# A change to a kernel

A Trainium2 kernel in Tile. Each change is traced through the code before it is run; then its result is given, and at the end why.

## The inputs

From the reference program:

~~~python
D_MODEL = 1024
BATCH = 1
SEQ = 2048
DEPTH = 1
DEC_BATCH = 8
DEC_SEQ = 16
PAST_LEN = 128
CHUNK = 64
GDN_HEADS = 4
GDN_HEAD_DIM = 128
GDN_WIDTH = GDN_HEADS * GDN_HEAD_DIM
SC_WIDTH = D_MODEL - GDN_WIDTH
GDN_CONV = 4
SC_CONV = 3
D_FF = -(-8 * D_MODEL // (3 * 256)) * 256
EPS = 1e-6
OFF_QKV = 3 * GDN_WIDTH
OFF_Z = OFF_QKV + GDN_WIDTH
OFF_B = OFF_Z + GDN_HEADS
OFF_A = OFF_B + GDN_HEADS
OFF_SB = OFF_A + SC_WIDTH
OFF_SC = OFF_SB + SC_WIDTH
IN_DIM = OFF_SC + SC_WIDTH
kernel_name = 'hybrid_gdn_shortconv_stream_step'
_drawn_inputs = setup_inputs
def setup_inputs(seed: int = 0) -> dict:
    key = jax.random.key(seed)
    ks = jax.random.split(key, 24)
    f32 = jnp.float32
    def nrm(k, shape, scale):
        return jax.random.normal(k, shape, f32) * scale
    def gain(k, shape):
        return 1.0 + 0.02 * jax.random.normal(k, shape, f32)
    dt = jnp.exp(jax.random.uniform(ks[9], (DEPTH, GDN_HEADS), f32, np.log(1e-3), np.log(1e-1)))
    return {
        'x_prompt': nrm(ks[0], (BATCH, SEQ, D_MODEL), 1.0),
        'x_sample': nrm(ks[1], (DEC_BATCH, DEC_SEQ, D_MODEL), 1.0),
        'cache_gdn_conv': nrm(ks[2], (DEPTH, DEC_BATCH, GDN_CONV - 1, 3 * GDN_WIDTH), 1.0),
        'state_gdn': nrm(ks[3], (DEPTH, DEC_BATCH, GDN_HEADS, GDN_HEAD_DIM, GDN_HEAD_DIM), 0.05),
        'cache_sc_conv': nrm(ks[4], (DEPTH, DEC_BATCH, SC_CONV - 1, SC_WIDTH), 1.0),
        'norm_mix_pre': gain(ks[5], (DEPTH, D_MODEL)),
        'w_in': nrm(ks[6], (DEPTH, D_MODEL, IN_DIM), D_MODEL ** -0.5),
        'conv_qkv_w': nrm(ks[7], (DEPTH, GDN_CONV, 3 * GDN_WIDTH), GDN_CONV ** -0.5),
        'a_log': jnp.log(jax.random.uniform(ks[8], (DEPTH, GDN_HEADS), f32, 1.0, 16.0)),
        'dt_bias': dt + jnp.log(-jnp.expm1(-dt)),
        'gdn_norm_w': gain(ks[10], (DEPTH, GDN_HEAD_DIM)),
        'conv_sc_w': nrm(ks[11], (DEPTH, SC_CONV, SC_WIDTH), SC_CONV ** -0.5),
        'w_o': nrm(ks[12], (DEPTH, D_MODEL, D_MODEL), D_MODEL ** -0.5),
        'norm_mix_post': gain(ks[13], (DEPTH, D_MODEL)),
        'norm_ffn_pre': gain(ks[14], (DEPTH, D_MODEL)),
        'w_gate': nrm(ks[15], (DEPTH, D_MODEL, D_FF), D_MODEL ** -0.5),
        'w_up': nrm(ks[16], (DEPTH, D_MODEL, D_FF), D_MODEL ** -0.5),
        'w_down': nrm(ks[17], (DEPTH, D_FF, D_MODEL), D_FF ** -0.5),
        'norm_ffn_post': gain(ks[18], (DEPTH, D_MODEL)),
    }
def setup_inputs(seed=0):
    import zlib
    import numpy as np
    out = dict(_drawn_inputs(seed))
    spreads = {}
    factors = {'gdn_norm_w': 5.744, 'norm_mix_post': 3.327, 'norm_ffn_pre': 3.429, 'norm_ffn_post': 5.037}
    for name, (base, spread) in spreads.items():
        noise = np.random.default_rng([zlib.crc32(name.encode()), seed]).standard_normal(out[name].shape)
        drawn = base * np.exp(spread * noise) if base else spread * noise
        out[name] = __import__('jax').numpy.asarray(drawn.astype(out[name].dtype))
    for name, factor in factors.items():
        out[name] = (out[name] * factor).astype(out[name].dtype)
    return out
~~~

## The kernel

This version passes the check below. Parts that the changes do not touch are left out, as marked.

~~~python
from contextlib import ExitStack
import numpy as np
import concourse.bass as bass
import concourse.tile as tile
from concourse import mybir
from concourse._compat import with_exitstack
F32 = mybir.dt.float32
F32R = mybir.dt.float32r
BF16 = mybir.dt.bfloat16
AF = mybir.ActivationFunctionType
ALU = mybir.AluOpType
PSUM = bass.MemoryType.PSUM
DRAM = bass.MemoryType.DRAM
P = 128
D = 1024
KD = D // P
H = 4
DFF = 2816
NF = DFF // P
NT = 17
SAMPLE = 16
NS = 8
LS = 16
EPS = 1e-6
NEG = -1.0e30
GROUPS = [[0, 1, 2], [3, 4, 5, 6], [7, 8, 9, 10], [11, 12, 16], [13, 14, 15]]
PLACE = {t: (gi, i) for gi, g in enumerate(GROUPS) for i, t in enumerate(g)}
MAXT = max(len(g) for g in GROUPS)
W1 = MAXT * P
WF = max(W1, 2 * P + NS * (LS + 3))
RAWG = -1
AX = mybir.AxisListType
# ... lines 33 to 40 stand in the diff
NPD, NPT, NPG = 3, 2, 2
NR, NKV, NACC = 3, 2, 3
XKB = 4
NHX = 2
NWB = 12
NDA = 6
NDR = 4
NWE = 4
NSP = 2
NDQ = 12
NDW = 21
FGROUPS = [list(range(0, 6)), list(range(6, 12)), list(range(12, 17))]
FPLACE = {t: (gi, i) for gi, g in enumerate(FGROUPS) for i, t in enumerate(g)}
FCHUNKS = [range(0, 4), range(4, 8), range(8, 12), range(12, 16), range(16, 22)]
FCH = {f: (ch, kk) for ch, c in enumerate(FCHUNKS) for kk, f in enumerate(c)}
CONSTS = {"ident": (0, 128), "ones": (128, 256), "tri_p": (256, 384), "tri_s": (384, 512),
          "blk_s": (512, 640), "smask": (640, 648), "neg_p": (648, 776), "neg_s": (776, 904)}
NCONST = 1416
def shape_constants():
    c = np.zeros((P, NCONST), np.float32)
    i = np.arange(P)
    c[:, 0:128] = np.eye(P)
    c[:, 128:256] = 1.0
    c[:, 256:384] = i[:, None] <= i[None, :]
    same = (i[:, None] // LS) == (i[None, :] // LS)
    c[:, 384:512] = same & (i[:, None] <= i[None, :])
    c[:, 512:640] = same
    c[:, 648:776] = np.where(c[:, 256:384] > 0, 0.0, NEG)
    c[:, 776:904] = np.where(c[:, 384:512] > 0, 0.0, NEG)
    c[:, 640:648] = (i[:, None] // LS) == np.arange(NS)[None, :]
    e = np.arange(512)[None, :]
    c[:, 904:1416] = e // 16 == 2 * (e % 16) + i[:, None] // 16 % 2
    return c
@with_exitstack
def kernel_body(
    ctx: ExitStack,
    tc: tile.TileContext,
    x,
    xT,
    xs0,
    w_in,
    w_ba,
    w_o,
    w_gu,
    w_dn,
    conv_w,
    sc_w,
    cache_c,
    cache_s,
    state,
    vecs,
    rows_,
    gates,
    gsc,
    consts,
    y,
    conv_p,
    sc_p,
    state_p,
    conv_s,
    sc_s,
    state_s,
):
    nc = tc.nc
    V, A, G, T = nc.vector, nc.scalar, nc.gpsimd, nc.tensor
# ... lines 106 to 115 left out
    x2d = [dram.tile([P, D], F32, name=f"x2d{t}") for t in range(NT)]
# ... lines 117 to 130 left out
    def rstd(small, ss, n, scale, eps, tag):
        m = small.tile([P, n], F32, tag=tag[0] + "m", name=tag + "m")
        V.tensor_scalar(out=m, in0=ss, scalar1=scale, scalar2=eps, op0=ALU.mult, op1=ALU.add)
        r = small.tile([P, n], F32, tag=tag + "r", name=tag + "r")
        G.tensor_tensor(out=r, in0=m, in1=neghalf[:, :n], op=ALU.pow)
        return r
# ... lines 137 to 140 left out
    ps_o, ps_a = ExitStack(), ExitStack()
    ps_p = ctx.enter_context(ExitStack())
    with ExitStack() as ph:
# ... lines 144 to 147 left out
        small = ph.enter_context(tc.tile_pool(name="small", bufs=2))
# ... lines 149 to 162 left out
        inner = ph.enter_context(ExitStack())
# ... lines 164 to 167 left out
        cp = inner.enter_context(tc.tile_pool(name="cp", bufs=2))
# ... lines 169 to 184 left out
        def split(xk, k, c, hi, lo):
# ... lines 186 to 188 left out
            V.scalar_tensor_tensor(l[:, :c], xk[:, :c], g_pre[:, k:k + 1],
                                   h[:, :c].bitcast(F32), op0=ALU.mult, op1=ALU.subtract)
            hi.append(h)
            lo.append(l)
        def x_rows_load(tiles, i, nx):
            if not i:
                nx["ss"] = small.tile([P, 2 * MAXT], F32, tag="xss", name="xss")
            nx["xt"] = []
            for q in range(2):
                xt = cp.tile([P, W1], F32, tag="x", name="xt")
                with tc.issue_after(wloads[-1].ins):
                    nc.sync.dma_start(out=xt, in_=x[tiles[i], :, q * 512:(q + 1) * 512])
                nx["xt"].append(xt)
        def x_rows(i, nx):
            for q, xt in enumerate(nx["xt"]):
                acc = nx["ss"][:, q * MAXT + i:q * MAXT + i + 1]
                with tc.issue_after(mark["A"].ins):
                    A.activation(xt, xt, AF.Square, accum_out=acc)
        def x_spread(tiles, nx):
            n = len(tiles)
            ss = nx["ss"]
            V.tensor_add(ss[:, :n], ss[:, :n], ss[:, MAXT:MAXT + n])
            nx["rb"] = spread(rstd(small, ss[:, :n], n, 1.0 / D, EPS, "x"), n)
            nx["hi"], nx["lo"], nx["xk"] = [], [], []
        def x_load(tiles, k, nx):
            c, (gi, _) = len(tiles) * P, PLACE[tiles[0]]
            xk = xbuf() if k < KD - 2 else cp.tile([P, W1], F32, tag="x", name="xt")
            o = sum(len(g) for g in GROUPS[:gi]) * P
            with tc.issue_after(wloads[-1].ins):
                nc.sync.dma_start(out=xk[:, :c], in_=xT[k, :, o:o + c])
            nx["xk"].append(xk)
        def x_norm(tiles, k, nx):
            c, xk = len(tiles) * P, nx["xk"][k]
            with tc.issue_after(mark["V"].ins):
# ... lines 223 to 227 left out
        def weights(j, gi):
# ... lines 229 to 231 left out
            if not (gi <= late or (gi == RAWG and j % 2)):
                wloads.append(nc.sync.dma_start(out=w2.bitcast(F32), in_=wsplit[j]))
                while stores:
                    stores.pop()()
# ... lines 236 to 243 left out
            wloads.append(wload)
            while stores:
                stores.pop()()
            if gi == late:
                stores.append(lambda: nc.sync.dma_start(out=wsplit[j], in_=w2.bitcast(F32)))
# ... lines 249 to 251 left out
        def fetch():
            if order:
                j, gi = order.pop(0)
                pending.append((j, *weights(j, gi)))
# ... lines 256 to 260 left out
        def taps(acc, raw, w, n):
            for d in range(n - 1):
                r = V.scalar_tensor_tensor(acc, raw(d), w[:, d:d + 1], acc, op0=ALU.mult, op1=ALU.add)
# ... lines 264 to 271 left out
        def conv_qkv(tiles, ci, ps, dst, rb):
# ... lines 273 to 276 left out
            acc = cp.tile([P, WF], F32, tag="acc", name="acc", bufs=NACC)
# ... lines 278 to 288 left out
            if rb is None and npr == n:
                A.activation(acc[:, :f], ps[:, :f], AF.Copy, scale=w[:, 3:4])
            else:
                A.activation(acc[:, :f], R[:, 3:3 + f], AF.Copy, scale=w[:, 3:4])
            mark["V"] = taps(acc[:, :f], lambda d: R[:, d:d + f], w, 4)
            mark["A"] = A.activation(dst[:, :pc], acc[:, :pc], AF.Silu)
            if npr < n:
                A.activation(sl(dst[:, pc:c]), segments(acc, pc, 0, 3 + LS)[:, :, 3:], AF.Silu)
# ... lines 297 to 301 left out
        def sumsq(ps, n, ss, h):
            sq = cp.tile([P, W1], F32, tag="cs", name="sq")
            A.activation(sq[:, :n * P], ps[:, :n * P], AF.Square)
            V.tensor_reduce(out=ss[:, :4 * n].rearrange("p (t h) -> p h t", h=H)[:, h], in_=sq[:, :n * P].rearrange("p (t d) -> p t d", d=P),
                            axis=AX.X, op=ALU.add)
        def sm(nm, w=4 * MAXT):
            return small.tile([P, w], F32, tag=nm, name=nm)
        def finish_block(j, ps, g):
            tiles, n, rb = g["tiles"], g["n"], g["rb"]
            c = n * P
            pc = g["npr"] * P
            kind, h = BLOCKS[j]
            if kind == "k":
                o = gp.tile([P, W1], F32, tag="kT", name="kT", bufs=H)
                conv_qkv(tiles, 4 + h, ps, o, rb)
                g["kT"].append(o)
# ... lines 318 to 322 left out
            if kind == "q":
                o = gp.tile([P, W1], F32, tag="qT", name="qT", bufs=H)
                conv_qkv(tiles, h, ps, o, rb)
                g["qT"].append(o)
# ... lines 327 to 352 left out
            if kind == "H":
                cs = g["cs"]
                g["acc"] = acc = cp.tile([P, WF], F32, tag="acc", name="acc", bufs=NACC)
# ... lines 356 to 366 left out
                mark["A"] = A.activation(acc[:, :f], u[:, 2:2 + f], AF.Copy, scale=w[:, 2:3])
                mark["V"] = taps(acc[:, :f], lambda d: u[:, d:d + f], w, 3)
            if kind == "B":
                acc = g["acc"]
                last = h == 3 and g["gi"] + 1 == len(GROUPS)
                yo = wk.tile([P, W1], F32, tag="ye", name="yo") if last else cp.tile([P, W1], F32, tag="cs", name="yo")
                V.tensor_mul(yo[:, :pc], acc[:, :pc], ps[:, :pc])
                if pc < c:
                    V.tensor_mul(v(yo), segments(acc, pc, 0, 2 + LS)[:, :, 2:], v(ps))
                if rb is not None:
                    V.tensor_mul(yo[:, :c], yo[:, :c], rb[:, :c])
                if last:
                    last_stores.append((mixs[g["gi"]][:, h, :], yo[:, :c]))
# ... lines 380 to 395 left out
        def gate_rates(g):
# ... lines 397 to 408 left out
            V.scalar_tensor_tensor(ab[:, :m], yv[:, :m], -1.0, yv[:, :m], op0=ALU.mult, op1=ALU.max)
# ... lines 410 to 412 left out
            V.scalar_tensor_tensor(cr[:, :m], u[:, :m], -1.0, e[:, :m], op0=ALU.add, op1=ALU.subtract)
# ... lines 414 to 422 left out
        def gate_sums(g):
# ... lines 424 to 440 left out
            with tc.issue_after(A.activation(tl[:, :m], tl[:, :m], AF.Exp).ins):
# ... lines 442 to 458 left out
            grow = dram.tile([4 * MAXT, P], F32, name=f"grow{g['gi']}")
# ... lines 460 to 462 left out
        def decay_mask(g):
            dt, nG = g["dt"], g["nG"]
            with tc.issue_after(mark["V"].ins):
                for i, t in enumerate(g["tiles"]):
                    for h in range(H):
                        V.scalar_tensor_tensor(dt[:, i, h, :], dt[:, i, h, :], nG[:, 4 * i + h:4 * i + h + 1],
                                               neg_s if t == SAMPLE else neg_p, op0=ALU.add, op1=ALU.add)
# ... lines 470 to 473 left out
        def key_norms(g):
            m = 4 * g["n"]
            ssk, c2, rt = g["ssk"], sm("c2"), sm("rt")
            V.tensor_scalar_add(ssk[:, :m], ssk[:, :m], EPS)
# ... lines 478 to 525 left out
        def level_a(g):
# ... lines 527 to 531 left out
            for i in range(npr):
                for h in range(H):
                    q = (4 * i + h) * 32
                    for b in (0, 64):
                        r1, r2 = slice(b, b + 32), slice(b + 32, b + 64)
                        T.matmul(ps[r2, q:q + 32], AU[r1, i, h, r2], td[r1, i, h, :], start=True, stop=True)
# ... lines 538 to 544 left out
        def level_b(g):
            npr, ud, xs = g["npr"], g["ud"], g["xs"]
            ps = bank()
            for i in range(npr):
                for h in range(H):
                    q = (4 * i + h) * 32
                    for b in (0, 64):
                        r1, r2 = slice(b, b + 32), slice(b + 32, b + 64)
                        T.matmul(ps[r2, q:q + 32], ud[r2, i, h, :], xs[r2, i, h, 0:32], start=True, stop=True)
                        T.matmul(ps[r1, q:q + 32], xs[r2, i, h, 0:32], ud[r2, i, h, :], start=True, stop=True)
            p4 = lambda r: ps[r, 0:128 * npr].rearrange("p (t h c) -> p t h c", t=npr, h=H)
            for b in (0, 64):
                r1, r2 = slice(b, b + 32), slice(b + 32, b + 64)
                V.tensor_scalar_mul(U[r1, :npr, :, r2], p4(r1), -1.0)
                if b == 0:
                    V.tensor_scalar_mul(AU[r2, :npr, :, r1], p4(r2), -1.0)
# ... lines 561 to 583 left out
        def out_norm(g, i, o):
            sso = small.tile([P, H], F32, tag="sso", name="sso")
            for h in range(H):
                A.activation(junko, o[:, h, :], AF.Square, accum_out=sso[:, h:h + 1])
            e = small.tile([P, H], F32, tag="sqe", name="sqe")
            V.tensor_scalar(out=e, in0=g["ssq"][:, 4 * i:4 * i + 4], scalar1=EPS, scalar2=P * P * EPS, op0=ALU.add, op1=ALU.mult)
            V.tensor_add(e, e, sso)
            f = rstd(small, e, H, 1.0 / P, 0.0, "of")
            for h in range(H):
                A.activation(o[:, h], o[:, h], AF.Copy, scale=f[:, h:h + 1])
        def out_turn(g, i, o):
# ... lines 595 to 598 left out
            V.scalar_tensor_tensor(ot, h4(ps), g_hd, g["sz"][:, :, i * P:(i + 1) * P], op0=ALU.mult, op1=ALU.mult)
            if i + 1 < g["npr"] or g["gi"] + 1 < len(GROUPS):
                nc.scalar.dma_start(out=mixo[g["tiles"][i]], in_=ot)
            else:
                last_stores.append((mixo[g["tiles"][i]], ot))
# ... lines 604 to 608 left out
        def chunk(g, i):
# ... lines 610 to 615 left out
            for h in range(H):
                q = 4 * i + h
                V.scalar_tensor_tensor(r[:, h], ps[:, h * P:(h + 1) * P], g["neG"][:, q:q + 1], g["vt"][:, h, i],
                                       op0=ALU.mult, op1=ALU.add)
# ... lines 620 to 637 left out
            for h in range(H):
                V.scalar_tensor_tensor(Sn[:, h, :], S[:, h, :], g["eL"][:, 4 * i + h:4 * i + h + 1],
                                       ps[:, h * P:(h + 1) * P], op0=ALU.mult, op1=ALU.add)
# ... lines 641 to 650 left out
        def sample_start(g, i):
# ... lines 652 to 656 left out
            G.tensor_tensor(out=kl, in0=g["kt"][:, :, i, :], in1=bc(g["tl"][:, 4 * i:4 * i + 4]), op=ALU.mult)
# ... lines 658 to 660 left out
        def sample_head(g, i, h):
# ... lines 662 to 674 left out
            V.scalar_tensor_tensor(r[:, h, :], ps[:, :P], smp["neG"][:, h:h + 1], g["vt"][:, h, i, :],
                                   op0=ALU.mult, op1=ALU.add)
# ... lines 677 to 704 left out
        def plan(g, nx, events):
            gi, n, npr = g["gi"], g["n"], g["npr"]
            def at(t, f, *a):
                events.setdefault(t, []).append(lambda: f(*a))
# ... lines 709 to 713 left out
            rates, sums, decay, mask, norms, pairs, load, store, levels, chunks = PLAN[n if gi else 0]
# ... lines 715 to 755 left out
            else:
                at(64, ahead, g)
        def ahead(g):
# ... lines 759 to 771 left out
        region = ph.enter_context(ExitStack())
        region.enter_context(tc.manual_schedule(engines={mybir.EngineType.PE}))
        tiles = GROUPS[0]
# ... lines 775 to 779 left out
        for k in range(KD):
            raw = (U if k < 4 else AU)[:, k % 4].rearrange("p h c -> p (h c)")[:, :c]
            nc.sync.dma_start(out=raw, in_=xs0[k])
            raws.append(raw)
# ... lines 784 to 787 left out
        for k, raw in enumerate(raws):
# ... lines 789 to 793 left out
            else:
                A.activation(sq[:, :c], raw, AF.Square)
                sqs.append(sq)
# ... lines 797 to 800 left out
            matmuls(firsts[q], pending[q][1:], hi, lo, c, range(KD))
        psn = tbank()
        for k, sq in enumerate(sqs):
            for i in range(n):
                T.matmul(psn[:, 2 * i:2 * i + 1], sq[:, i * P:(i + 1) * P], ones[:, 0:1], start=(k == 0 and i == 0),
                         stop=(k == 3 and i == n - 1), skip_group_check=True)
        rx = rstd(small, psn[:, :2 * n].rearrange("p (t c) -> p t c", c=2)[:, :, 0], n, 1.0 / D, EPS, "x")
        started = mark["hi"].ins
        inputs = ExitStack()
        inputs.enter_context(tc.issue_after(started))
        late()
        cw = gp.tile([P, 12, 4], F32, name="cw")
        scw = gp.tile([P, 4, 3], F32, name="scw")
        nc.scalar.dma_start(out=cw, in_=conv_w)
        nc.scalar.dma_start(out=scw, in_=sc_w)
        cch = gp.tile([P, 12, NS, 3], F32, name="cch")
        sch = gp.tile([P, 4, NS, 2], F32, name="sch")
        nc.scalar.dma_start(out=cch, in_=cache_c)
        nc.scalar.dma_start(out=sch, in_=cache_s)
        hist = gp.tile([P, 12, 3], F32, name="hist")
        shist = gp.tile([P, 4, 2], F32, name="shist")
        G.memset(hist, 0.0)
        G.memset(shist, 0.0)
        al = gp.tile([P, 4], F32, name="al")
        nega = gp.tile([P, 4], F32, name="nega")
        nc.scalar.dma_start(out=al, in_=gates[0].partition_broadcast(P))
        A.activation(nega, al, AF.Exp)
        V.tensor_scalar_mul(nega, nega, -1.0)
        gsct = gp.tile([16, 1], F32, name="gsct")
        nc.scalar.dma_start(out=gsct, in_=gsc)
        gbia = gp.tile([16, 1], F32, name="gbia")
        V.memset(gbia, 0.0)
        nc.scalar.dma_start(out=gbia[4:8, :], in_=gates[1].unsqueeze(1))
        wba_r = gp.tile([P, KD, 8], F32, name="wba_r")
        nc.scalar.dma_start(out=wba_r, in_=w_ba)
        inputs.close()
        wba = gp.tile([P, KD, 16], F32R, name="wba")
        A.copy(wba[:, :, 0:8], wba_r)
        V.tensor_sub(wba[:, :, 8:16], wba_r, wba[:, :, 0:8].bitcast(F32))
        gps = gate_matmuls(hi, lo, n)
        rb = spread(rx, n)
        rb2 = small.tile([P, W1], F32, tag="rb2", name="rb2", bufs=1)
        V.tensor_mul(rb2[:, :c], rb[:, :c], rb[:, :c])
        G.memset(U, 0.0)
        events = {}
        for gi, tiles in enumerate(GROUPS):
            g = new_group(gi, hi, lo, rb)
            if gi == 0:
                g["rb2"] = rb2
            nx = {} if gi + 1 < len(GROUPS) else None
            plan(g, nx, events)
            c = len(tiles) * P
            for slot, j in enumerate(SEQS[gi > 0]):
                jj, *w = pending.pop(0)
                assert jj == j
                early = gi == 0 and slot < NPD
                ps = firsts[slot] if early else psd.tile([P, 512], F32, tag="d", name="dbank")
                for s, ks in enumerate((range(0, 3), range(3, 6), range(6, 8))):
                    if not early:
                        matmuls(ps, w, hi, lo, c, ks)
# ... lines 861 to 867 stand in the diff
                            gate_products(g, gps)
                    for f in events.pop(3 * slot + s, ()):
                        f()
            if nx is not None:
                next_rows(gi + 1, nx)
                hi, lo, rb = nx["hi"], nx["lo"], None
            events = {t - 3 * len(BLOCKS): f for t, f in events.items()}
            if SAMPLE in tiles:
                nc.scalar.dma_start(out=conv_s, in_=cch)
                nc.scalar.dma_start(out=sc_s, in_=sch)
        for t in sorted(events):
            for f in events[t]:
                f()
        region.close()
        nc.scalar.dma_start(out=state_p, in_=now["S"])
        nc.scalar.dma_start(out=conv_p, in_=hist)
        nc.scalar.dma_start(out=sc_p, in_=shist)
        inner.close()
        op = ps_o.enter_context(tc.tile_pool(name="op", bufs=1, reuse_waits="tile", side="right"))
        oa = ps_a.enter_context(tc.tile_pool(name="oa", bufs=1, reuse_waits="tile", side="right"))
        pft = ps_p.enter_context(tc.tile_pool(name="pft", bufs=3, space=PSUM, reuse_waits="tile"))
        gpost = op.tile([P, D], F32, name="gpost")
        ojunk = op.tile([P, 512], BF16, name="ojunk")
        spare = [op.tile([P, D], F32, tag="hx", name="hx"), op.tile([P, KD, P], F32, tag="ht", name="ht"),
                 oa.tile([P, KD, P], F32, tag="mr", name="mr")]
        wo = {k: [oa.tile([P, D], F32R, name=f"{nm}{k}") for nm in ("woh", "wol")] for k in reversed(range(KD))}
        woh, wol = ([wo[k][q] for k in range(KD)] for q in range(2))
        ready_m = []
        def mix_split(v):
            mh = oa.tile([P, KD // 2, P], F32R, tag="mh", name="mh", bufs=3)
            ml = oa.tile([P, KD // 2, P], F32R, tag="ml", name="ml", bufs=3)
            A.copy(mh, v)
            V.tensor_sub(ml, v, mh.bitcast(F32))
            return mh, ml
        for k in range(KD):
            wh, wl = wo[k]
            if k < len(early_w):
                for q, v in enumerate(early_w[k]):
                    a, b = (h4(w[:, 512 * q:512 * q + 512]) for w in (wh, wl))
                    A.copy(a, v)
                    V.tensor_sub(b, v, a.bitcast(F32))
            else:
                wr = op.tile([P, D], F32, tag="xo", name="wor", bufs=2)
                nc.sync.dma_start(out=wr, in_=w_o[k])
                A.copy(wh, wr)
                V.tensor_sub(wl, wr, wh.bitcast(F32))
            if k < 2:
                ready_m.append(mix_split(early_m[k]))
# ... lines 916 to 922 stand in the diff
                nc.sync.dma_start(out=mr[0], in_=mixo[t])
                gi, i = PLACE[t]
# ... lines 925 to 930 stand in the diff
                for j in range(4):
                    k = 4 * kh + j
                    for ci, (m_, w_) in enumerate(((mh, woh), (mh, wol), (ml, woh))):
                        for n in range(2):
                            T.matmul(pss[n], m_[:, j, :], w_[k][:, n * 512:(n + 1) * 512],
                                     start=(k == 0 and ci == 0), stop=(k == KD - 1 and ci == 2))
            ss = op.tile([P, 4], F32, tag="oss", name="oss", bufs=2)
            for n in range(2):
                A.activation(ojunk, pss[n], AF.Square, accum_out=ss[:, n:n + 1])
            V.tensor_add(ss[:, 0:1], ss[:, 0:1], ss[:, 1:2])
            r = rstd(op, ss[:, 0:1], 1, 1.0 / D, EPS, "ox")
            for n in range(2):
                c = slice(n * 512, (n + 1) * 512)
                V.scalar_tensor_tensor(pss[n], pss[n], r, gpost[:, c], op0=ALU.mult, op1=ALU.mult)
                V.tensor_add(xt[:, c], xt[:, c], pss[n])
            nc.scalar.dma_start(out=x2d[t], in_=xt)
            for n in range(2):
                A.activation(ojunk, xt[:, n * 512:(n + 1) * 512], AF.Square, accum_out=ss[:, 2 + n:3 + n])
            V.tensor_add(ss[:, 2:3], ss[:, 2:3], ss[:, 3:4])
            r = rstd(op, ss[:, 2:3], 1, 1.0 / D, EPS, "oy")
            hx = op.tile([P, D], F32, tag="hx", name="hx") if t else spare[0]
            V.tensor_scalar_mul(hx, xt, r)
            ht = op.tile([P, KD, P], F32, tag="ht", name="ht") if t else spare[1]
            for n in range(2):
                ps = pft.tile([P, 512], F32, tag="t", name="ftbank")
                for q in range(4):
                    k = 4 * n + q
                    T.transpose(ps[:, q * P:(q + 1) * P], hx[:, k * P:(k + 1) * P], ident)
                V.tensor_mul(ht[:, 4 * n:4 * n + 4, :], ps.rearrange("p (k c) -> p k c", k=4),
                             g_ffn[:, 4 * n:4 * n + 4].unsqueeze(2).broadcast_to([P, 4, P]))
            gi, i = FPLACE[t]
# ... lines 962 to 967 stand in the diff
        nbank[0] += 1
        pool, tag = (psd, "d") if i < NPD else (pst, "t") if i < NPD + NPT else (pft, "t")
        return pool.tile([P, 512], F32, tag=tag, name="fbank")
    dring, dprep, cast, wl = {}, [], [], []
    def down_chunk(ch):
        c = len(FCHUNKS[ch]) // 2
        def load(q):
            r = []
            for f in (FCHUNKS[ch][2 * q], FCHUNKS[ch][2 * q + 1]):
                t = dr.tile([P, D], F32, tag="dr", name="dr", bufs=4)
                with tc.issue_after(wl[0].ins) if not dring else ExitStack():
                    nc.sync.dma_start(out=t, in_=w_dn[f])
                r += [t[:, :512], t[:, 512:]]
            return r
        def part(i, q):
            b11, b12, b21, b22 = raw[q]
            if i == 1:
                V.tensor_sub(b11, b12, b11)
            elif i == 2:
                V.tensor_sub(b12, b22, b12)
            elif i == 3:
                V.tensor_sub(b11, b22, b11)
            elif i == 5:
                V.tensor_sub(b11, b11, b21)
            v = (b11, b11, b12, b11, b21, b11, b22)[i]
            n = len(dring)
            m = n % NDW
            pool, b = (dr, NDR) if m < NDR else (da, NDQ) if m < NDR + NDQ else (dn, NDW - NDR - NDQ)
            w = pool.tile([P, 2, 512], F32R, tag="dw", name="dw", bufs=b)
            with tc.issue_after(cast[0].ins) if cast else ExitStack():
                A.copy(w[:, 0], v)
            e = V if n % 3 == 2 else G
            e.tensor_tensor(out=w[:, 1], in0=v, in1=w[:, 0].bitcast(F32), op=ALU.subtract)
            dring[ch, i, q] = w
        raw = {}
        for lo in range(0, c, 2):
            qs = range(lo, min(lo + 2, c))
            for q in qs:
                raw[q] = load(q)
                yield
            for i in range(7):
                for q in qs:
                    part(i, q)
                    yield
    def prep_step(n):
        for _ in range(n):
            if dprep:
                try:
                    next(dprep[0])
                except StopIteration:
                    dprep.pop(0)
    dorder = range(len(FCHUNKS))
    late = ctx.enter_context(ExitStack())
    KH = KD // 2
    PARTS = ("B11", "T3", "T1", "T2", "B21", "T4", "B22")
    HW = max(len(g) for g in FGROUPS) * P // 2
    with ExitStack() as ph:
        fp = ph.enter_context(tc.tile_pool(name="fp", bufs=1, reuse_waits="tile"))
        def ffn_load(gi, fs):
            hw = len(FGROUPS[gi]) * P // 2
# ... lines 1028 to 1034 left out
        def ffn_sums(gi, hs, fs):
            hw = len(FGROUPS[gi]) * P // 2
            t3, t2 = [], []
            for k in range(KH):
                b11, b12, b21, b22 = blocks(gi, hs, k)
                t3.append(fs.tile([P, HW], F32, tag="t3", name="ft3", bufs=KH)[:, :hw])
                V.tensor_sub(t3[k], b22, b12)
                V.tensor_sub(b12, b12, b11)
                if gi:
                    t2.append(fs.tile([P, HW], F32, tag="t2", name="ft2", bufs=KH)[:, :hw])
                    V.tensor_sub(t2[k], b22, b12)
                else:
                    t2.append(b12)
            return t3, t2
        def ffn_prep(gi, hs, sums):
# ... lines 1050 to 1052 left out
            for nm in PARTS:
                for k in range(KH):
# ... lines 1055 to 1065 left out
                    X[nm][0].append(h)
                    X[nm][1].append(l)
                yield X
        with tc.tile_pool(name="fs", bufs=1, reuse_waits="tile") as fs:
            hs = list(ffn_load(0, fs))
            prep = ffn_prep(0, hs, ffn_sums(0, hs, fs))
            for t in range(O_SPLIT, O_SPLIT + len(PARTS)):
                hid = next(prep)
                o_tile(t)
# ... lines 1075 to 1080 left out
        def gu_weights(gi, f):
            pool = fb if (gi * NF + f) % 2 else fe
            rg = pool.tile([P, D], F32, tag="rg", name="rg")
            ru = pool.tile([P, D], F32, tag="ru", name="ru")
# ... lines 1085 to 1113 left out
        def ffetch(n=7):
            if n == 7 and not forder:
                return
            if not fpend or len(fpend[-1][2]) == 7:
                gi, f = forder.pop(0)
                fpend.append((gi, f, [], gu_weights(gi, f)))
            for _ in range(n):
                fpend[-1][2].append(next(fpend[-1][3]))
# ... lines 1122 to 1138 left out
        for t in range(O_SPLIT + len(PARTS), NT):
            if t == NT - 1:
                ffetch(NWE)
            o_tile(t)
# ... lines 1143 to 1145 left out
        side = ExitStack()
        fd = side.enter_context(tc.tile_pool(name="fd", bufs=1, reuse_waits="tile", side="right"))
        ffetch(7 - NWE)
        def gate_up(gi, f, X, banks):
            n = len(FGROUPS[gi])
            hw = n * P // 2
            g_, f_, W, _ = fpend.pop(0)
# ... lines 1153 to 1166 left out
            (V if gi else G).tensor_tensor(out=s7, in0=s7, in1=s5, op=ALU.add)
# ... lines 1168 to 1171 left out
            (V if gi else G).tensor_tensor(out=s7, in0=s7, in1=u2, op=ALU.add)
# ... lines 1173 to 1201 left out
        held, first_parts = {}, []
        for gi in range(len(FGROUPS)):
# ... lines 1204 to 1207 left out
            for f in range(NF):
                gate_up(gi, f, hid, gu_start(gi, f, hid))
                if gi + 1 < len(FGROUPS):
                    if 4 <= f < 4 + KD:
                        with tc.issue_after(wl[0].ins):
                            hs.append(next(hload))
                    if f == NF - 6:
                        t3 = ffn_sums(gi + 1, hs, fd)
                elif f == 10:
                    side.close()
                    dr = late.enter_context(tc.tile_pool(name="dr", bufs=1, reuse_waits="tile", side="right"))
                    c = len(FCHUNKS[0]) // 2
                    a = dr.tile([P, 2, c * P], F32, name="ar0")
                    with tc.issue_after(wl[0].ins):
                        nc.sync.dma_start(out=a, in_=partd[0][0][0, :, 0:2].rearrange("p i q c -> p i (q c)"))
                    first_parts = [dr.tile([P, 2, c * P], F32R, name=f"as0{i}") for i in range(2)]
                    for i, b in enumerate(first_parts):
                        A.copy(b[:, 0], a[:, i])
                        V.tensor_sub(b[:, 1], a[:, i], b[:, 0].bitcast(F32))
                    dprep += [down_chunk(ch) for ch in dorder]
                    prep_step(2)
                elif 10 < f <= 10 + NDR:
                    prep_step(1)
    with ExitStack() as ph:
        da = ph.enter_context(tc.tile_pool(name="da", bufs=1, reuse_waits="tile"))
        dn = ph.enter_context(tc.tile_pool(name="dn", bufs=1, reuse_waits="tile"))
        MC = max(len(c) for c in FCHUNKS)
        def acc_add(dst, ps, eng=V):
            if eng is V:
                V.tensor_add(dst, dst, ps)
            else:
                G.tensor_tensor(out=dst, in0=dst, in1=ps, op=ALU.add)
        def rows(u):
            gi, j = u
            g, hw = FGROUPS[gi][0] * P, len(FGROUPS[gi]) * P // 2
            n = P if j < len(FGROUPS[gi]) // 2 else 64
            return [(g + j * P, n), (g + hw + j * P, n)]
        yr = y.rearrange("t p d -> (t p) d")
        def load_x2(xt, p0, r0, n):
            while n:
                t, o = divmod(r0, P)
                m = min(n, P - o)
                nc.sync.dma_start(out=xt[p0:p0 + m], in_=x2d[t][o:o + m])
                p0, r0, n = p0 + m, r0 + m, n - m
        def split(v, e, first=False):
            n = v.shape[-1]
            a = da.tile([P, 2, MC * P // 2], F32R, tag="as", name="as", bufs=NDA)
            ins = A.copy(a[:, 0, :n], v)
            if first:
                cast[:] = [ins]
            e.tensor_tensor(out=a[:, 1, :n], in0=v, in1=a[:, 0, :n].bitcast(F32), op=ALU.subtract)
            return a
        def load_parts(src, lo, hi):
            n = src.shape[-2] * P
            a = da.tile([P, 4, MC * P // 2], F32, tag="ar", name="ar", bufs=3)
            nc.sync.dma_start(out=a[:, :hi - lo, :n], in_=src[:, lo:hi].rearrange("p i q c -> p i (q c)"))
            return [a[:, i, :n] for i in range(hi - lo)]
        def product(ps, ch, a, i, start):
            c = len(FCHUNKS[ch]) // 2
            while (ch, i, c - 1) not in dring:
                prep_step(1)
            for q in range(c):
                w = dring[ch, i, q]
# ... lines 1271 to 1295 stand in the diff
            else:
                acc_add(dst, ps)
        def down_pair(ch, u, last):
            gi, j = u
            c = len(FCHUNKS[ch]) // 2
            end = ch == len(FCHUNKS) - 1
            src = partd[gi][ch][j]
            ready = first_parts if (ch, u) == (0, pairs[0]) else []
            parts = (ready or load_parts(src, 0, 2)) + load_parts(src, 2, 4) + load_parts(src, 4, 7)
            if u not in acc:
                acc[u] = dn.tile([P, 4, 512], F32, name=f"acc{gi}_{j}")
            a1, a3, a2, a4 = (acc[u][:, i] for i in range(4))
            b1, b2, b3, b4 = (fbank() for _ in range(4))
            for i, (b, mid, dst) in enumerate(((b1, True, a4), (b2, True, a4), (b3, True, a4), (b4, True, a4),
                                               (b1, False, a1), (b2, False, a2), (b3, False, a3))):
                product(b, ch, ready[i] if i < len(ready) else split(parts[i], V if i in ((0,) if end else (0, 3)) else G, bool(ready)), i, mid)
                if dst is a4 and i:
                    acc_add(a4, b)
                else:
                    evac(dst, b, ch)
                if last:
                    prep_step(c)
            cast.clear()
            if end:
                V.tensor_sub(a2, a4, a2)
# ... lines 1321 to 1327 stand in the diff
            if u not in acc:
                acc[u] = dn.tile([P, 2, 512], F32, name="accs")
            c1, c2 = acc[u][:, 0], acc[u][:, 1]
            b1, b2 = fbank(), fbank()
            a1, a2 = split(a1, V), split(a2, V)
            product(b1, ch, a1, 0, True)
            product(b2, ch, a1, 1, True)
            evac(c2, b1, ch)
            product(b1, ch, a2, 4, False)
            product(b2, ch, a2, 6, False)
            end = ch == len(FCHUNKS) - 1
            with tc.high_priority() if end else ExitStack():
                evac(c1, b1, ch)
                acc_add(c2, b2)
            if end:
                r1, r2 = rows(u)
# ... lines 1344 to 1350 stand in the diff
                gpo = dn.tile([P, D], F32, name="gpo")
                nc.sync.dma_start(out=gpo, in_=rows_[1].partition_broadcast(P))
                junk = dn.tile([P, 512], BF16, name="junkd")
            spare = 0 if end else NDW - 7 * (len(chunk) // 2) + 2
            for k, u in enumerate(pairs):
                down_pair(ch, u, k == len(pairs) - 1)
                if k == 0 and not end:
                    down_single(ch, single)
                elif 2 <= k <= 6:
                    prep_step(spare * (k - 1) // 5 - spare * (k - 2) // 5)
            if end:
                down_single(ch, single)
def pack(i):
    f = {k: np.asarray(v) for k, v in i.items()}
    a = {}
    a["x"] = np.concatenate([f["x_prompt"].reshape(16, P, D), f["x_sample"].reshape(1, P, D)])
    xt = a["x"].reshape(NT * P, D).T.reshape(KD, P, NT * P)
    a["xT"] = np.concatenate([xt[:, :, t * P:(t + 1) * P] for g in GROUPS for t in g], axis=2)
    a["xs0"] = a["xT"][:, :, :len(GROUPS[0]) * P]
    w = f["w_in"][0]
    off = {"q": 0, "k": 512, "v": 1024, "z": 1536, "B": 2056, "C": 2568, "H": 3080}
    order = [("k", h) for h in range(4)] + [("v", h) for h in range(4)] + [("q", h) for h in range(4)]
    order += [("z", h) for h in range(4)]
    for b in range(4):
        order += [("C", b), ("H", b), ("B", b)]
    a["w_in"] = np.stack([w[:, off[c] + P * b:off[c] + P * (b + 1)].reshape(KD, P, P).transpose(1, 0, 2) for c, b in order])
    a["w_ba"] = w[:, 2048:2056].reshape(KD, P, 8).transpose(1, 0, 2)
    a["w_o"] = f["w_o"][0].reshape(KD, P, D)
    gu = np.stack([f["w_gate"][0], f["w_up"][0]])
    a["w_gu"] = gu.reshape(2, KD, P, NF, P).transpose(3, 0, 2, 1, 4)
    a["w_dn"] = f["w_down"][0].reshape(NF, P, D)
    a["conv_w"] = f["conv_qkv_w"][0].reshape(4, 12, P).transpose(2, 1, 0)
    a["sc_w"] = f["conv_sc_w"][0].reshape(3, 4, P).transpose(2, 1, 0)
    a["cache_c"] = f["cache_gdn_conv"][0].reshape(NS, 3, 12, P).transpose(3, 2, 0, 1)
    a["cache_s"] = f["cache_sc_conv"][0].reshape(NS, 2, 4, P).transpose(3, 2, 0, 1)
    a["state"] = f["state_gdn"][0]
    a["vecs"] = np.concatenate([f["norm_mix_pre"][0].reshape(KD, P).T, f["norm_ffn_pre"][0].reshape(KD, P).T,
                                f["gdn_norm_w"][0].reshape(1, P).T], axis=1)
    a["rows"] = np.concatenate([f["norm_mix_post"], f["norm_ffn_post"]])
    a["gates"] = np.concatenate([f["a_log"], f["dt_bias"]])
    a["gsc"] = np.array(([-1.0] * 4 + [1.0] * 4) * 2, np.float32).reshape(16, 1)
    a["consts"] = shape_constants()
    return {k: np.ascontiguousarray(v) for k, v in a.items()}
_OUTS = [("y", (NT, P, D)), ("conv_p", (P, 12, 3)), ("sc_p", (P, 4, 2)), ("state_p", (P, H, P)),
         ("conv_s", (P, 12, NS, 3)), ("sc_s", (P, 4, NS, 2)), ("state_s", (NS, H, P, P))]
def kernel(**inputs):
    import concourse.bacc as bacc
    from concourse.bass_utils import run_bass_kernel_spmd
    nc = bacc.Bacc("TRN2", target_bir_lowering=False, num_devices=1, dynamic_dma_scratch_size=1024)
    arrays, args = {}, []
    for name, a in pack(inputs).items():
        arrays[f"in_{name}"] = a
        args.append(nc.dram_tensor(f"in_{name}", a.shape, mybir.dt.from_np(a.dtype), kind="ExternalInput").ap())
    for name, shape in _OUTS:
        args.append(nc.dram_tensor(f"out_{name}", shape, F32, kind="ExternalOutput").ap())
    with tile.TileContext(nc, schedule_with_timeline_sim=TLS) as tc:
        kernel_body(tc, *args)
    r = run_bass_kernel_spmd(nc, [arrays], core_ids=[0])
    o = {name: np.asarray(r.results[0][f"out_{name}"]) for name, _ in _OUTS}
    return (
        o["y"][:16].reshape(1, 2048, D),
        o["y"][16].reshape(8, 16, D),
# ... lines 1413 to 1419 left out
~~~

## The check

Each version is built for the chip and then run in the instruction-level simulator with its race detector on. The run must end, and the outputs must be finite and agree with the reference within bounds. A version can fail by a data race, a semaphore race, a deadlock, NaN or inf, wrong values, a read of memory that it has not written, or a refusal by the build. The simulator fills memory that was never written with NaN and refuses most reads of bytes that still belong to an earlier tile. Tile gives a tile its slot at its first write; tiles of one tag take their slots in the order in which the code first writes them, while other ready work may be reordered; a deadlock over slots is found when the kernel is built. The race detector takes semaphore waits and drains, with what follows from them, as order. Queue order serves between TensorE's matmuls and transposes, except in the row-tile case below; on another engine it does not order a compute instruction's write after an earlier compute instruction's read, whatever the distance. It also counts as data races, when nothing orders them, two engines on one PSUM bank and 32-partition quadrant, reads included; two matmuls from different row tiles of one tiling mode into one bank and quadrant; and two Pool instructions in which different Q7 cores both read or both write the same 16 partitions, the cores being counted from each operand's start partition. A wait on an engine's compute instruction covers its earlier compute instructions. Most reads of SBUF or PSUM bytes last written under another tensor's name are refused, padding included.

## Change 1, to the kernel above

~~~diff
--- before.py
+++ after.py
@@ -33,8 +33,8 @@
 BLOCKS = [(kind, h) for kind in "kvqz" for h in range(H)] + [(kind, b) for b in range(4) for kind in "CHB"]
 SEQS = ([0, 12, 1, 13, 2, 14, 3, 15, 8, 16, 9, 17, 10, 18, 11, 19, 4, 20, 5, 21, 6, 7, *range(22, 28)],
         [*range(0, 4), *range(8, 12), *range(12, 16), *range(4, 8), *range(16, 28)])
-PLAN = {0: (13, 18, 20, 26, 30, 32, 36, 50, (53, 56, 58, 60), 70),
-        3: (6, 12, 15, 22, 17, 27, 31, 47, (51, 54, 56, 58), 61),
+PLAN = {0: (13, 18, 20, 26, 34, 35, 39, 53, (64, 67, 69, 71), 73),
+        3: (6, 12, 15, 22, 17, 27, 31, 47, (51, 54, 57, 59), 61),
         4: (6, 12, 15, 20, 17, 24, 29, 42, (45, 48, 50, 52), 55)}
 TLS = True
 O_SPLIT = 8
@@ -861,7 +861,7 @@
                     if s == 2:
                         later = finish_block(j, ps, g)
                         if later:
-                            wait = 6 if gi else 7 if BLOCKS[j][0] == "v" else 10
+                            wait = 10 - n if gi else 7 if BLOCKS[j][0] == "v" else 13
                             events.setdefault(3 * slot + wait, []).insert(0, later)
                         fetch()
                         if gi == 0 and slot == 0:
@@ -916,7 +916,8 @@
         for a, b in last_stores:
             nc.sync.dma_start(out=a, in_=b)
         nc.sync.dma_start(out=gpost, in_=rows_[0].partition_broadcast(P))
-        def o_tile(t):
+        def o_load(t):
+            mr = None
             if t:
                 m = oa.tile([P, KD, P], F32, tag="mr", name="mr") if t > 1 else spare[2]
                 mr = m[:, 0:4], m[:, 4:8]
@@ -925,6 +926,10 @@
                 nc.sync.dma_start(out=mr[1], in_=mixs[gi][:, :, i * P:(i + 1) * P])
             xt = op.tile([P, D], F32, tag="xo", name="xo", bufs=2)
             nc.sync.dma_start(out=xt, in_=x[t])
+            return mr, xt
+        ahead = []
+        def o_tile(t):
+            mr, xt = ahead.pop() if ahead else o_load(t)
             pss = [psd.tile([P, 512], F32, tag="d", name="dbank"), tbank()]
             for kh in range(2):
                 mh, ml = mix_split(mr[kh]) if t else ready_m[kh]
@@ -962,6 +967,7 @@
             nc.scalar.dma_start(out=hTd[gi][:, :, i * P:(i + 1) * P], in_=ht)
         for t in range(O_SPLIT):
             o_tile(t)
+        ahead.append(o_load(O_SPLIT))
     nbank = [0]
     def fbank():
         i = nbank[0] % 8
@@ -1271,25 +1277,31 @@
                 for ci, (x_, y_) in enumerate(((0, 0), (0, 1), (1, 0))):
                     T.matmul(ps, a[:, x_, q * P:(q + 1) * P], w[:, y_], start=(start and q == 0 and ci == 0),
                              stop=(q == c - 1 and ci == 2), skip_group_check=True)
-        def finish(v, places, tail=False):
+        def finish(v, places, tail=False, hold=False):
             xt = dr.tile([P, D], F32, tag="dr", name="xr", bufs=4)
             for p0, (r0, n) in places:
                 load_x2(xt, p0, r0, n)
             ss = dn.tile([P, 2], F32, tag="ss2", name="fss2", bufs=2)
             for h in range(2):
-                if h and tail:
-                    V.scalar_tensor_tensor(junk, v[:, h], 1.0, v[:, h], op0=ALU.mult, op1=ALU.mult, accum_out=ss[:, h:h + 1])
-                else:
-                    A.activation(junk, v[:, h], AF.Square, accum_out=ss[:, h:h + 1])
+                A.activation(junk, v[:, h], AF.Square, accum_out=ss[:, h:h + 1])
             V.tensor_add(ss[:, 0:1], ss[:, 0:1], ss[:, 1:2])
-            r = rstd(dn, ss[:, 0:1], 1, 1.0 / D, EPS, "f2")
+            r = rstd(dn, ss[:, 0:1], 1, 1.0 / D, EPS, "f3" if tail else "f2")
             for h in range(2):
-                V.tensor_mul(v[:, h], v[:, h], gpo[:, 512 * h:512 * h + 512])
-            for h in range(2):
+                ins = V.tensor_mul(v[:, h], v[:, h], gpo[:, 512 * h:512 * h + 512])
+            def rest(h, ins=None):
                 c = slice(512 * h, 512 * h + 512)
-                V.scalar_tensor_tensor(xt[:, c], v[:, h], r, xt[:, c], op0=ALU.mult, op1=ALU.add)
+                with tc.issue_after(ins.ins) if ins else ExitStack():
+                    ins = V.scalar_tensor_tensor(xt[:, c], v[:, h], r, xt[:, c], op0=ALU.mult, op1=ALU.add)
                 for p0, (r0, n) in places:
                     (nc.sync if h else nc.scalar).dma_start(out=yr[r0:r0 + n, c], in_=xt[p0:p0 + n, c])
+                return ins
+            if hold:
+                held_rows.append(rest)
+                return
+            for h in range(2):
+                if tail:
+                    held_rows[0](h, ins)
+                ins = rest(h)
         def evac(dst, ps, ch):
             if ch == 0:
                 A.copy(dst, ps)
@@ -1321,7 +1333,7 @@
                 V.tensor_sub(a3, a4, a3)
                 r1, r2 = rows(u)
                 finish(acc[u][:, 0:2], [(0, r1)])
-                finish(acc[u][:, 2:4], [(0, r2)])
+                finish(acc[u][:, 2:4], [(0, r2)], hold=last)
         def down_single(ch, u):
             src = lastd[ch]
             a1, a2 = load_parts(src, 0, 2)
@@ -1344,7 +1356,7 @@
                 finish(acc[u], [(0, r1), (64, r2)], True)
         pairs = [(gi, j) for gi, g in enumerate(FGROUPS) for j in range(len(g) // 2)]
         single = (len(FGROUPS) - 1, len(FGROUPS[-1]) // 2)
-        acc = {}
+        acc, held_rows = {}, []
         for ch, chunk in enumerate(FCHUNKS):
             end = ch == len(FCHUNKS) - 1
             if ch == 1:
~~~

### Trace

1. The hunks, in order.
- `PLAN` rows 0 and 3: event times move later (norms 30→34, pairs 32→35, load 36→39, store 50→53, levels 53..60→64..71, chunks 70→73; row 3 levels 56,58→57,59).
- `wait` for the deferred part of `finish_block`: `10 - n` for later groups, 13 for non-v blocks of group 0.
- `o_load(t)` is split from `o_tile`: tags "mr" (pool `oa`, one slot), "xo" (pool `op`, two slots); new list `ahead`.
- `ahead.append(o_load(O_SPLIT))` is traced before `fp` and `fs` open.
- `finish`: Square always on ScalarE into `junk`; `rstd` tags "f3"/"f2"; the final add and the `yr` stores move into `rest`, which can be held. Tags "dr" (4 slots), "ss2" (2 slots).
- `hold=last` on the second `finish` of the last pair; `held_rows` is created.

2. What is `n` in `10 - n`? The main loop assigns `c` but not `n`. The visible use before it is `spread(rx, n)` and `psn[:, :2 * n]` for `tiles = GROUPS[0]`, so `n` is 3 there. `plan` and `finish_block` bind `n` locally. The later `for n in range(2)` loops sit inside `o_tile`. So `wait` is 7 for every gi > 0, one third-slot later than the former 6, whatever the group size.

3. Does every deferred event land on a step still to be visited? The key is `3 * slot + wait`, set at s == 2, so it exceeds the current step `3 * slot + 2`. Keys of 84 and over are shifted by `3 * len(BLOCKS)` = 84 into the next group, or run in the final `sorted(events)` loop. None is dropped.

4. Group 0, deferred work against its consumers. In `SEQS[0]` the k blocks 0..3 stand at slots 0, 2, 4, 6. With wait 13 the keys are 13, 19, 25, 31 (before: 10, 16, 22, 28). `norms` was 30 and is 34; `pairs` is 35. The last k part at 31 precedes 34, a margin of 3 against 2 before. The q blocks 8..11 stand at slots 8, 10, 12, 14: keys 37, 43, 49, 55 if they defer. The v blocks at slots 16, 18, 20, 21 keep wait 7: keys 55, 61, 67, 70. `chunks` starts at 73, after all of them. A q part and a v part may share key 55; each is inserted, both run.

5. Groups 1 to 4. In `SEQS[1]` the k blocks are at slots 0..3: keys 7, 10, 13, 16 (before 6, 9, 12, 15). `norms` is 17 in rows 3 and 4, so 16 still precedes it. The q blocks at slots 4..7 give 19, 22, 25, 28. `pairs` is 24 or 27; the former last q key, 27, was already past 24, so in row 4 `pairs` did not need it. In row 3 the old key 27 ran ahead of `pairs` through `insert(0, ...)`, and the new key 28 runs after it; row 4 suggests no such need, but the lines of `plan` that place the pair steps are left out. The v blocks at slots 12..15 give 43, 46, 49, 52, below `chunks` 55 and 61. For C/H/B blocks, what `later` holds is left out.

6. Order inside `PLAN`. Row 0: mask 26 < norms 34 < pairs 35 < load 39 < store 53 < levels 64, 67, 69, 71 < chunks 73; the sequence is kept. Row 3: 47 < 51, 54, 57, 59 < 61. Since chunks of group 0 start three steps later, they spill further past 84 into group 1, where tags such as "kT" (`bufs=H`) are rewritten from step 2. The chunk spacing and the PSUM `bank()` rotation are left out; a slot cycle here cannot be shown from the printed lines.

7. The name `ahead`. `def ahead(g)` and `ahead = []` share the scope of `kernel_body`. `at(64, ahead, g)` passes the function as an argument at plan time, and all events have run before `region.close()`. The rebinding comes after and touches nothing.

8. `o_load` for t = 0 returns `mr = None`, and `o_tile` uses `ready_m[kh]` when t is 0. For t = 0..7 `ahead` is empty and the trace order is as before. For t = 8 the loads are traced right after `o_tile(7)`. "mr" has one slot: tile 8's first write waits on the two `mix_split` reads of tile 7, all traced earlier. "xo": tile 8 takes the slot of tile 6, whose readers (`x2d` store, Square, `hx` multiply) are earlier too. No other "mr" or "xo" tile is written before `o_tile(8)` pops the pair; t = 9 finds the list empty and loads normally. `mixo[8]` and `mixs[2]` were stored in the first phase. `op` and `oa` belong to `ps_o`/`ps_a`, which outlive the `with ph` block, as `o_tile(8..16)` needs. If the loads now queue ahead of `ffn_load` on SP, they depend on nothing behind them, so no cycle forms.

9. `finish`, held path. At ch = 4, pairs are 3 + 3 + 2 = 8; `last` is k = 7. The second `finish` loads `xt`, squares, forms `r` (tag "f2r"), multiplies by `gpo`, appends `rest` and returns. `rest` closes over that call's `xt`, `v`, `r`, `places`. `down_single` then calls `finish(..., True)`: h = 0 runs held `rest(0, ins)`, own `rest(0)`, h = 1 held `rest(1, ins)`, own `rest(1)`. Both halves of both row sets reach `yr`, each once. `held_rows[0]` exists because `end` runs the pairs first.

10. Slots held across the gap. Held `r` is "f2r"; the tail uses "f3r", a new tag, so a one-slot pool `dn` does not make the tail's `r` wait on reads traced after it. `m` has tag `tag[0] + "m"` = "fm" for both; the held `m` is released by its own Pool pow. "ss2" is read before the hold. "dr": the held `xt` keeps one of four slots, the tail's `xt` needs another. Weight loads on "dr" are over by then: `product` forced every (4, i, 2) entry in the first pair, and `prep_step` only pops a spent generator. `down_single` uses "ar", "as", `fbank`, `accs`, none tied to the held tiles. Added space is 4 bytes of data per partition for "f3r".

11. `issue_after(ins.ins)`: the edge points from the held add to the tail's last `tensor_mul` (h = 0) or the tail's `rest(0)` add (h = 1), both earlier VectorE instructions that do not depend on the held add. `ins` is truth-tested as an instruction object or None. The DMAs are outside the block. Operands are all SBUF from partition 0, scalar `r` is [P, 1] fp32, legal on VectorE.

12. The Square now always on ScalarE: `junk` is then written by one engine only, `accum_out` fills both `ss` columns before `V.tensor_add`, a dependency Tile tracks. The removed VectorE branch carried only its own waits; the sum is the same quantity.

13. Weighing. No printed line gives a certain fault. Possible ones, in order: a slot deadlock or late consumer from the moved events in the left-out `plan` lines, then a TensorE bank conflict in the manually scheduled region. The moved numbers keep producers ahead of `norms` and `chunks` (31 < 34, 16 < 17, 52 < 55). The riskiest new access is the held read of `r` and `xt` after the tail's `rstd`, closed by `"f3" if tail else "f2"` and `bufs=4`. The version is expected to pass.

Verdict before the run: it passes the check (chance of passing: 80 in 100).

### Result

The version passed the check. It also gave the right result on a Trainium2 chip.

## Why change 1 passed

A near version deadlocked:

~~~text
DeadlockException: Deadlock detected!
Tile f2r_24900 (needed by I-24901, InstTensorTensor from kernel.py::135) is waiting for a slot of tag 'f2r' (without tag= or offset=, a tile's tag is its name) of pool 'dn' (bufs=1); all of that tag's slots are held by f2r_24838.
If the tiles on a line above must be live at the same time, raise bufs= for their tag or give some of them another tag.
  line 1417, in kernel: with tile.TileContext(nc, schedule_with_timeline_sim=TLS) as tc:
~~~

From that version to this one:

~~~diff
--- before.py
+++ after.py
@@ -968,4 +968,5 @@
         for t in range(O_SPLIT):
             o_tile(t)
+        ahead.append(o_load(O_SPLIT))
     nbank = [0]
     def fbank():
@@ -1285,5 +1286,5 @@
                 A.activation(junk, v[:, h], AF.Square, accum_out=ss[:, h:h + 1])
             V.tensor_add(ss[:, 0:1], ss[:, 0:1], ss[:, 1:2])
-            r = rstd(dn, ss[:, 0:1], 1, 1.0 / D, EPS, "f2")
+            r = rstd(dn, ss[:, 0:1], 1, 1.0 / D, EPS, "f3" if tail else "f2")
             for h in range(2):
                 ins = V.tensor_mul(v[:, h], v[:, h], gpo[:, 512 * h:512 * h + 512])
~~~

The weakest place is the held `rest`. With `hold=last`, the second `finish` of the last pair returns before its two `scalar_tensor_tensor` adds have read `r`, so that tile stays live into the tail's `finish`.

The message gives the rule: pool `dn` has `bufs=1`, and tiles that must be live together need more slots or another tag. In the near version both calls pass `"f2"` to `rstd`. `f2r_24900`, needed by the `G.tensor_tensor(out=r, ..., op=ALU.pow)` instruction I-24901, waits for the slot held by `f2r_24838`; these are the tail's `r` and the held `r`, since only the tail's call changes its tag between the two versions, and the other differing line, `ahead.append(o_load(O_SPLIT))`, takes no tile of pool `dn`.

The code closes the cycle. At h = 1, `held_rows[0](h, ins)` issues the held add, under `tc.issue_after(ins.ins)`, after the tail's `rest(0)` add. That add reads the tail's `r`, which needs the slot that only the held add can free. Tile found this while building, so no program resulted.

`"f3" if tail else "f2"` gives the tail's `r` its own tag `f3r`. The other `"f2"` calls share the slot safely, because their readers of `r` depend on no later tile of that tag. The "fm" tile is freed by its own pow, and the two live `xt` fit in `bufs=4`.

The trace in hindsight. The forecast was right. Step 10 decided it: "Held `r` is "f2r"; the tail uses "f3r"", and the near version's message confirms the one-slot pool. Step 11 lists the h = 1 edge to the tail's `rest(0)` add but does not join it to step 10, though that edge is what closes the cycle. Step 2 rested on a left-out binding of `n`; steps 4 to 6 rested on the left-out `plan` lines and `later` bodies. The pass settles those doubts for this version: key 28 after `pairs` 27, the later spill of chunks, and the bank conflict ranked in step 13 caused no failure.

To carry over. When a change defers the last readers of a tile past a later call of the same helper, list each tile the deferred closure holds, with its tag and `bufs`. Check whether the later call takes the same tag while an `issue_after` edge places the deferred reader behind it.
